# A change to a kernel

A Trainium2 kernel in Tile. Each change is traced through the code before it is run; then its result is given, and at the end why.

## The inputs

From the reference program:

~~~python
D_MODEL = 1024
BATCH = 1
SEQ = 256
DEPTH = 1
HEAD_DIM = 64
N_HEADS_FOX = 8
N_HEADS_MOBA = 8
FOX_WIDTH = N_HEADS_FOX * HEAD_DIM
MOBA_WIDTH = N_HEADS_MOBA * HEAD_DIM
MIX_WIDTH = FOX_WIDTH + MOBA_WIDTH
IN_WIDTH = 3 * FOX_WIDTH + 3 * MOBA_WIDTH + N_HEADS_FOX
Q_BLOCK = 128
MOBA_BLOCK = 256
MOBA_TOPK = 3
MOBA_Q_CHUNK = 64
NUM_BUCKETS = 32
MAX_DISTANCE = 128
N_EXPERTS = 32
TOP_K = 4
D_EXPERT = D_MODEL
SWIGLU_LIMIT = 7.0
SWIGLU_ALPHA = 1.702
EXPERT_ROW_BLOCK = 128
RMS_EPS = 1e-6
D_FF = 2816
F_GROUPS = 4
F_GROUP_CH = 128
F_WIDTH = F_GROUPS * F_GROUP_CH
DA_HEADS = 4
DA_HEAD_DIM = 64
DA_V_DIM = 2 * DA_HEAD_DIM
QK_WIDTH = DA_HEADS * 2 * DA_HEAD_DIM
V_WIDTH = DA_HEADS * DA_V_DIM
GATE_WIDTH = 2 * D_MODEL
IN_WIDTH_2 = F_WIDTH + 2 * QK_WIDTH + V_WIDTH + GATE_WIDTH
REL_BUCKETS = 32
REL_MAX_DIST = 128
NORM_EPS = 1e-6
SUBLN_EPS = 1e-5
_drawn_inputs = setup_inputs
def setup_inputs(seed=0):
    out = dict(first_inputs(seed))
    for name, value in second_inputs(seed + 1).items():
        if name != "x":
            out[name + "_2"] = value
    return out
def setup_inputs(seed=0):
    import zlib
    import numpy as np
    out = dict(_drawn_inputs(seed))
    spreads = {}
    factors = {'g_post_ffn': 3.39,
     'b_router': 2.841,
     'b_gate_up': 8.0,
     'b_down': 8.0,
     'ffn1_norm_2': 6.884,
     'mix_norm_2': 4.402,
     'lambda_q2_2': 37.52,
     'lambda_k2_2': 200.0,
     'subln_g_2': 179.325,
     'ffn2_norm_2': 29.562,
     'final_norm_2': 22.516,
     'rel_bias_2': 7.101,
     'lambda_k1_2': 4.118}
    for name, (base, spread) in spreads.items():
        noise = np.random.default_rng([zlib.crc32(name.encode()), seed]).standard_normal(out[name].shape)
        drawn = base * np.exp(spread * noise) if base else spread * noise
        out[name] = jnp.asarray(drawn.astype(out[name].dtype))
    for name, factor in factors.items():
        out[name] = (out[name] * factor).astype(out[name].dtype)
    return out
~~~

## The kernel

This version passes the check below. Parts that the changes do not touch are left out, as marked.

~~~python
import numpy as np
from contextlib import ExitStack
import concourse.bass as bass
import concourse.tile as tile
from concourse import mybir
import concourse._compat as _compat
def _quiet(msg, *args, **kwargs):
    pass
_compat.warn_once_per_call_stack = _quiet
_compat.log.warn_once_per_call_stack = _quiet
try:
    bass.log.warn_once_per_call_stack = _quiet
# ... lines 13 to 16 left out
BF = mybir.dt.bfloat16
# ... lines 18 to 22 left out
PSUM = bass.MemoryType.PSUM
AX = mybir.AxisListType
T, D, KD = 256, 1024, 8
NE, SL = 32, 64
# ... lines 27 to 39 left out
def _consts():
    p = np.arange(128)
    ident = np.eye(128)
    ones = np.ones((128, 128))
# ... lines 44 to 50 left out
    c1 = np.concatenate([ident, ones, iota, sel3, sel4], axis=1).astype(np.float32)
# ... lines 52 to 57 left out
    for g, (a, b) in enumerate(((0, 5), (2, 3), (1, 5), (2, 4))):
        r = slice(8 * g, 8 * g + 8)
# ... lines 60 to 78 left out
def build(tc, A, out, dbg=None):
# ... lines 80 to 83 left out
    keep = ctx.enter_context(tc.tile_pool(name="keep", bufs=1))
    rings = []
    def open_ring(n):
        cm = tc.tile_pool(name=f"ring{len(rings)}", bufs=1, reuse_waits="tile")
        rings.append({"pool": cm.__enter__(), "cm": cm, "slots": [None] * n})
# ... lines 89 to 101 left out
    ident, ones, iota, sel3 = c1[:, 0:128], c1[:, 128:256], c1[:, 256:384], c1[:, 384:416]
    sel4 = c1[:, 416:424]
    def V(name, j=None):
        a, b = _V[name]
        return vecs[:, a:b] if j is None else vecs[:, a + j:a + j + 1]
    plan = []
    def add(key, src, cols=4096, parts=128):
        plan.append((key, src, cols, parts))
# ... lines 110 to 118 left out
    for e in range(NE):
# ... lines 120 to 141 left out
    index = {it[0]: i for i, it in enumerate(plan)}
    tiles = {}
    state = {"issued": 0, "done": {}}
    first2 = index["ffn1", "gu", 0]
    last_e = index["gu", NE - 1, 0]
    second_e = index["dn", 1, 0]
    def fill():
        while state["issued"] < len(plan):
            i = state["issued"]
            key, src, cols, parts = plan[i]
            if src is None:
# ... lines 153 to 155 left out
            free = [(state["done"].get(c, 0) if c is not None else -1, r, n)
                    for r, rg in enumerate(rings[:1 if i >= first2 else 2 if i >= last_e else 4 if i >= second_e else 5])
                    for n, c in enumerate(rg["slots"]) if c is None or c in state["done"]]
# ... lines 159 to 181 left out
    def split(pool, src, shape, tag, bufs, pattern=None):
        hi = pool.tile(shape, F32R, name=tag + "h", bufs=bufs)
        lo = pool.tile(shape, F32R, name=tag + "l", bufs=bufs)
        nc.scalar.activation(hi, src, AF.Copy)
        nc.vector.tensor_tensor(lo, src, hi.bitcast(F32), op=OP.subtract)
        return hi, lo
    class Stream:
# ... lines 189 to 191 left out
        def _make(self, n):
            while self.made < min(n, len(self.pieces)):
                key, view, last = self.pieces[self.made]
# ... lines 195 to 204 left out
                nc.scalar.activation(dh, src, AF.Copy)
                nc.vector.tensor_tensor(dl, src, dh.bitcast(F32), op=OP.subtract)
                if last:
# ... lines 208 to 214 left out
        def ahead(self, n=None):
            self._make(self.used + (self.bufs - 1 if n is None else n))
    def cols(key, kk=KD, tiles_=4):
        out_ = []
        for j in range(tiles_):
            for h in range(kk // 4):
                out_.append((key, lambda c, j=j, h=h: c.rearrange("p (k n) -> p k n", k=kk)[
# ... lines 222 to 242 left out
    LNEXP = "natural_log_exp_and_others"
    nc.scalar.preload_act_table_set(LNEXP)
# ... lines 245 to 247 left out
    ps = fs.enter_context(tc.tile_pool(name="psa", bufs=2, space=PSUM))
    fp = ExitStack()
    pw = fp.enter_context(tc.tile_pool(name="pw", bufs=1, side="right"))
# ... lines 251 to 259 left out
    wr = keep.tile([128, KD, NE], F32, name="wr")
# ... lines 261 to 304 left out
    def ada_rows(j, r, tag="sc"):
# ... lines 306 to 312 left out
        if r == 0:
            ada_row[0] = pa.tile([128, 256], F32, name="row", bufs=1)
            nc.scalar.activation(ada_row[0], p, AF.Copy)
        else:
            nc.vector.tensor_add(ada_row[0], ada_row[0], p)
    def ada_sum(n, dst, b, row=None, tag="sc", bufs=2):
        row = ada_row.pop(0) if row is None else row
# ... lines 320 to 324 left out
    def sumsq_tile(pool, pst, src, k, n=KD, eng="act"):
        sq = pool.tile([128, T], F32, name="sq", bufs=3)
        nc.scalar.activation(sq, src, AF.Square)
        nc.tensor.matmul(pst, lhsT=ones, rhs=sq, start=(k == 0), stop=(k == n - 1), skip_group_check=True)
    pss = ps.tile([128, T], F32, name="sc", bufs=2)
    for k in range(KD):
        sumsq_tile(pa, pss, xT[:, k], k)
    ada_rows(0, 0)
    def newton():
        ada_cols(0, 0, 8)
        return pa.tile([128, T], F32, name="sq", bufs=3)
    rs = rstd_of(pa, pss, D, 1e-6, newton)
# ... lines 337 to 345 left out
    ws = Stream(pw, pieces, 4)
    first = [ps.tile([128, 2, T], F32, name="vv", bufs=2) for _ in range(2)]
    first += [ps.tile([128, 2, T], F32, name="mm") for _ in range(2)]
    def first_products(n, k):
        wh, wl = ws.get()
        for j in range(4):
            s = slice(128 * j, 128 * j + 128)
# ... lines 353 to 368 left out
    def high(k):
        ht[k] = pa.tile([128, T], F32, name="sq", bufs=3)
        nc.scalar.activation(ht[k], xr[:, k], AF.Identity, bias=mod[:, k:k + 1], scale=gm[:, k:k + 1])
        nc.scalar.activation(hh[:, k], ht[k], AF.Copy)
    def low(k):
        (nc.gpsimd if k else nc.vector).tensor_tensor(hl[:, k], ht.pop(k), hh[:, k].bitcast(F32), op=OP.subtract)
    def ahead(n):
        ws.ahead(min(n, 16 - ws.used))
    P = first_products
    seq = [(normed, 0), (normed, 1), (shift, 0), (scale, 0), (high, 0), (low, 0), (ahead, 1), (scale, 1), (high, 1),
           (low, 1), (ahead, 2)]
    seq += [(normed, k) for k in range(2, 6)] + [(ahead, 4), (P, 0, 0), (normed, 6), (normed, 7)]
    for q in range(4):
# ... lines 382 to 388 left out
        seq += [(P, 0, k + 1), (P, 1, k), (P, 1, k + 1), (ahead, 4)]
# ... lines 390 to 419 left out
    def proj_tile(st, p, bh, bl, kk=KD):
        for h in range(kk // 4):
            wh, wl = st.get()
            for i in range(4):
                k = 4 * h + i
                s = slice(128 * i, 128 * i + 128)
                mm3(p, wh[:, s], wl[:, s], bh[:, k], bl[:, k], k == 0, k == kk - 1)
            st.ahead()
    def proj_tok(st, p, bh, bl, between=None):
        for k in range(KD):
# ... lines 430 to 432 left out
            for tt in range(2):
                s = slice(128 * tt, 128 * tt + 128)
                mm3(p[tt], bh[:, k, s], bl[:, k, s], wh, wl, k == 0, k == KD - 1)
            st.ahead()
        return p
    bg = keep.tile([128, 3072], BF, name="bg")
    def expert_bias(i):
        b = chunk(("bexp",)) if i < 8 else None
        s, r = zip(*((slice(384 * j, 384 * j + 384), rest[:, 384 * (j % 4):384 * (j % 4) + 384])
                     for j in (i, i - 1, i - 3)))
        if i < 8:
            nc.scalar.activation(bg[0:96, s[0]], b[0:96, s[0]], AF.Copy)
            nc.gpsimd.tensor_tensor(r[0][0:64], b[0:64, s[0]], bg[0:64, s[0]], op=OP.subtract)
        if 1 <= i < 9:
            nc.scalar.activation(bg[0:64, s[1]], r[1][0:64], AF.Copy)
            nc.gpsimd.tensor_tensor(r[1][0:32], r[1][0:32], bg[0:32, s[1]], op=OP.subtract)
        if i >= 3:
            nc.vector.tensor_copy(bg[0:32, s[2]], r[2][0:32])
        if i == 7:
            release(("bexp",))
    def q_tile(n, j):
        p = ps.tile([128, T], F32, name="mm")
        proj_tile(ws, p, hh, hl)
        nc.scalar.activation(qT[n][:, j], p, AF.Copy, scale=0.125)
    def k_tile(n, j):
        p = ps.tile([128, T], F32, name="mm")
        proj_tile(ws, p, hh, hl)
        nc.vector.tensor_copy(kT[n][:, j], p)
    proj_out("a")
    for j in range(2):
        nc.vector.tensor_copy(kT["a"][:, 2 * j:2 * j + 2], first[2 + j])
        nc.scalar.activation(qT["a"][:, 2 * j:2 * j + 2], first[j], AF.Copy, scale=0.125)
    for j in range(4):
        nc.gpsimd.tensor_copy(wf[:, :, 8 * j:8 * j + 8], wf8)
    ws.ahead()
    pf = ps.tile([128, T], F32, name="mm")
    proj_tile(ws, pf, hh, hl)
    z = pf8.tile([32, T], F32, name="z")
    az = pa.tile([32, T], F32, name="sq", bufs=3)
# ... lines 472 to 480 left out
    def cum_of(hd):
        cum[hd] = pf8.tile([32, T], F32R, name="cumS", bufs=2)
        nc.scalar.activation(cum[hd], cum["A"], AF.Copy, scale=sel32[0:32, hd:hd + 1])
# ... lines 484 to 488 left out
    def forget_b():
# ... lines 490 to 492 left out
        hi = pa.tile([32, T], F32R, name="sq", bufs=3)
        lo = pa.tile([32, T], F32, name="sq", bufs=3)
        t = pa.tile([32, T], F32, name="sq", bufs=3)
        cum["A"] = pf8.tile([32, T], F32, name="z")
        nc.scalar.activation(hi, pc, AF.Copy)
# ... lines 498 to 510 left out
    for tt, p in enumerate(proj_tok(ws, [ps.tile([128, 512], F32, name="mm") for _ in range(2)], hh, hl, between)):
# ... lines 512 to 515 left out
    def scores(h):
# ... lines 517 to 525 left out
        for i, nk in enumerate((128, 256)):
            qs = slice(128 * i, 128 * i + 128)
# ... lines 528 to 532 left out
    def soft(h):
# ... lines 534 to 539 left out
        for i, (c0, c1_, b0) in enumerate(((0, 128, 128), (128, 384, 0))):
# ... lines 541 to 547 left out
    def trans(h):
# ... lines 549 to 553 left out
        if h % 2 or h > 7:
            nc.scalar.activation(st_[h], pt, AF.Copy)
        else:
            nc.vector.tensor_copy(st_[h], pt)
    def pv(h):
# ... lines 559 to 565 left out
        o = slice(64 * (h % 2), 64 * (h % 2) + 64)
# ... lines 567 to 574 left out
    def mixT(j, tag="sc", bufs=2):
# ... lines 576 to 579 left out
        nc.scalar.activation(mh[:, j], pt, AF.Copy)
        nc.vector.tensor_tensor(ml[:, j], pt, mh[:, j].bitcast(F32), op=OP.subtract)
    proj_out("b")
    for h in range(8):
# ... lines 584 to 600 left out
        if h < 2:
            for k in range(4 * h, 4 * h + 4):
                if k == 4 * h + 2:
                    soft(h)
                wh, wl = ws.get()
                for tt in range(2):
                    t_ = slice(128 * tt, 128 * tt + 128)
                    mm3(pvb[tt], hh[:, k, t_], hl[:, k, t_], wh, wl, k == 0, k == 7)
                ws.ahead()
# ... lines 610 to 633 left out
    def out_products(n):
        for _ in range(n):
            k, c, tt = units.pop(0)
            if tt == 0:
                piece[c] = ws.get()
            wh, wl = piece[c]
            s = slice(128 * tt, 128 * tt + 128)
            mm3(wacc[c, tt], mh[:, k, s], ml[:, k, s], wh, wl, k == 0, k == KD - 1)
            if tt == 1:
                ws.ahead()
# ... lines 644 to 646 left out
    def modulation():
# ... lines 648 to 652 left out
        gain_["w"] = pa.tile([128, KD, NE], F32, name="wrg")
# ... lines 654 to 656 left out
    def along(dst, col, tag="sc", bufs=2, cs=(0, 1)):
        for c in cs:
# ... lines 659 to 662 left out
            if dst[0] is None or c and dst[1] is None:
                dst[c] = p
            elif len(dst) == 2:
                nc.scalar.activation(dst[c], p, AF.Copy)
            else:
                for i in range(2):
                    nc.scalar.activation(dst[2 * c + i], p[:, 256 * i:256 * i + 256], AF.Copy)
# ... lines 670 to 679 left out
    for h in range(8, 17):
# ... lines 681 to 707 left out
        if h == 14:
            lgc = pa.tile([128, NE], F32, name="lgc")
            p = ps.tile([128, NE], F32, name="sc", bufs=2)
# ... lines 711 to 714 left out
        if h == 15:
            xt = pa.tile([128, 2, D], F32, name="qkb")
            nc.scalar.dma_start(xt, A["x"])
            lgk = keep.tile([128, KD, NE], F32, name="wr")
            xw = lgk[:, 4:6]
            p = logits_rows(slice(0, T), "sc", 2)
            r = pa.tile([128, T], F32, name="sq", bufs=3)
            nc.vector.tensor_copy(r, p)
        if h == 16:
            p = ps.tile([128, 2, NE], F32, name="sc", bufs=2)
# ... lines 725 to 748 left out
    def squares(tt, c, src):
        junk = pa.tile([128, 512], BF, name="row", bufs=1)
        nc.scalar.activation(junk, src, AF.Square, scale=1.0 / 32.0, accum_out=ssq[:, tt, c:c + 1])
# ... lines 752 to 763 left out
    def half(c):
        return slice(512 * c, 512 * c + 512)
# ... lines 766 to 775 left out
    def taken(tt, eng):
        for c in range(2):
            d, p = xT[:, 4 * c:4 * c + 4, 128 * tt:128 * tt + 128], flip.pop((tt, c))
            if eng[c] == "a":
                nc.scalar.activation(d, p, AF.Copy)
# ... lines 781 to 786 left out
    def gain_h2(tt):
        for i in range(4):
            s = slice(256 * i, 256 * i + 256)
            nc.gpsimd.tensor_mul(h2t[:, tt, s], xt[:, tt, s], gfb[i])
    gfb = [pa.tile([128, 256], F32, name="mix", bufs=4) for _ in range(4)]
    pl = ps.tile([128, 2, NE], F32, name="mix", bufs=1)
    posm = keep.tile([128, 2, NE], F32, name="posm")
    gate = keep.tile([128, 2, NE], F32, name="gate")
    cnt = keep.tile([1, NE + 1], I32, name="cnt")
# ... lines 796 to 799 left out
    lrow = pa.tile([128, T], F32, name="sq", bufs=3)
    def logits_of(tt):
        t = slice(128 * tt, 128 * tt + 128)
# ... lines 803 to 845 left out
    rows = [pa.tile([128, 256], F32, name="sq", bufs=3) for _ in range(2)]
    for i in range(2):
        nc.scalar.activation(rows[i], pa_[:, 256 * i:256 * i + 256], AF.Copy)
# ... lines 849 to 851 left out
    lr = pa.tile([128, 2, NE], F32, name="lr")
# ... lines 853 to 860 left out
    pp = ps.tile([128, 2, NE], F32, name="mm", bufs=2)
    nc.tensor.matmul(pp[:, 0], lhsT=strict, rhs=mk[:, 0], start=True, stop=True, skip_group_check=True)
    nc.tensor.matmul(pp[:, 1], lhsT=ones, rhs=mk[:, 0], start=True, stop=False, skip_group_check=True)
    nc.tensor.matmul(pp[:, 1], lhsT=strict, rhs=mk[:, 1], start=False, stop=True, skip_group_check=True)
    pcnt = ps.tile([1, NE], F32, name="mm", bufs=2)
    for tt in range(2):
        nc.tensor.matmul(pcnt, lhsT=ones[:, 0:1], rhs=mk[:, tt], start=(tt == 0), stop=(tt == 1))
# ... lines 868 to 876 left out
    nc.vector.tensor_copy(cnt[:, 0:NE], pcnt)
    nc.vector.tensor_reduce(cnt[:, NE:NE + 1], pcnt, axis=AX.X, op=OP.max)
# ... lines 879 to 897 left out
    xe = pe.tile([128, 4, 128], F32, name="xe", bufs=2)
    nc.scalar.activation(xe, p, AF.Copy)
    fs.close()
    ps = fm.enter_context(tc.tile_pool(name="pse", bufs=1, space=PSUM, reuse_waits="tile"))
    big = ExitStack()
    pacc = big.enter_context(tc.tile_pool(name="pacc", bufs=1, space=PSUM, side="right", reuse_waits="tile"))
    acc2 = [pacc.tile([128, 2, T], F32, name=f"acc{i}") for i in range(4)]
    acc = [acc2[k // 2][:, k % 2] for k in range(KD)]
    sel = pe.tile([128, NE], BF, name="sel")
    nc.vector.tensor_copy(sel, sel3)
    def slots(e, r, pair=None, S=None):
        z, nb = ("z", 1) if r else ("", 2)
        po = posm[:, :, e]
        if r:
            po = pe.tile([128, 2], F32, name="poz")
            nc.vector.tensor_scalar(po, posm[:, :, e], float(-(32 + SL * r)), None, op0=OP.add)
        made, S = S, pe.tile([128, 2, SL], F32, name="S" + z, bufs=nb) if S is None else S
        alone = r or e == NE - 1
        if alone or e % 2 == 0:
            pair = pe.tile([128, 2, 128], F32, name="Sg" + z, bufs=nb)
        c = slice(0, 128) if alone else slice(SL * (e % 2), SL * (e % 2) + SL)
        for tt in range(2):
            if made is None:
                nc.vector.tensor_scalar(S[:, tt], iota[:, 0:SL], po[:, tt:tt + 1], None, op0=OP.is_equal)
            nc.vector.tensor_scalar(pair[:, tt, c], iota[:, c], po[:, tt:tt + 1], gate[:, tt, e:e + 1],
                                    op0=OP.is_equal, op1=OP.mult)
        return S, pair
    def gather(S):
        p = ps.tile([128, 512], F32, name="rot", bufs=2)
        for tt in range(2):
            for h in range(2):
                nc.tensor.matmul(p[64 * h:64 * h + 64], lhsT=S[:, tt], rhs=h2t[:, tt, 512 * h:512 * h + 512],
                                 start=(tt == 0), stop=(tt == 1), skip_group_check=True)
        x = pe.tile([128, 512], F32, name="glu", bufs=1)
        nc.scalar.activation(x, p, AF.Copy)
        return x
    def gatherT(x, r=0):
        return actT(x, pl8.tile([128, 4, 128], F32, name="xez") if r else pe.tile([128, 4, 128], F32, name="xe", bufs=2))
    def sgT(Sg, r=0, n=128):
        p = ps.tile([128, T], F32, name="rot", bufs=2)
        for tt in range(2):
            nc.tensor.transpose(p[0:n, 128 * tt:128 * tt + 128], Sg[:, tt, 0:n], ident)
        s = pe.tile([128, T], F32, name="SgT" + ("z" if r else ""), bufs=1)
        nc.scalar.activation(s[0:n], p[0:n], AF.Copy)
        return s
    def again(src):
        w = pl8.tile([128, D], F32, name="wz", bufs=1)
        nc.sync.dma_start(w, src)
        return w
    def gate_up(e, xe, r=0, hook=None):
        pg = ps.tile([128, 512], F32, name="h", bufs=2)
        pl_ = ps.tile([128, 512], F32, name="h", bufs=2)
        lse = sel[0:96, e:e + 1].to_broadcast([96, SL])
        for j in range(4):
            w = None if r else chunk(("gu", e, j)).rearrange("p (k f) -> p k f", k=2)
            for i, p in enumerate((pg, pl_)):
                if j == 0:
                    for hf in range(2):
                        c = 1024 * i + 512 * hf
                        nc.tensor.matmul(p[64 * hf:64 * hf + 64], lhsT=lse, rhs=bg[0:96, c:c + 512], start=True,
                                         stop=False, skip_group_check=True)
                for kk in range(2):
                    k = 2 * j + kk
                    if r:
                        wk = again(A["w_gate_up"][e, 128 * k:128 * k + 128, 1024 * i:1024 * i + 1024])
                    else:
                        wk = w[:, kk, 1024 * i:1024 * i + 1024]
                    x = xe[:, k % 4, 64 * (k // 4):64 * (k // 4) + 64]
                    for hf in range(2):
                        nc.tensor.matmul(p[64 * hf:64 * hf + 64], lhsT=x, rhs=wk[:, 512 * hf:512 * hf + 512],
                                         start=False, stop=(k == KD - 1), skip_group_check=True)
            if hook:
                hook(j)
        g = pe.tile([128, 512], F32, name="glu", bufs=1)
        nc.vector.tensor_scalar(g, pg, 7.0, None, op0=OP.min)
        s = pe.tile([128, 512], F32, name="sig", bufs=1)
        nc.scalar.activation(s, g, AF.Sigmoid, scale=1.702)
        nc.vector.tensor_mul(s, g, s)
        l = pe.tile([128, 512], F32, name="yz" if r else "lin", bufs=1)
        for c in (slice(0, 256), slice(256, 512)):
            nc.vector.tensor_scalar(l[:, c], pl_[:, c], 7.0, -7.0, op0=OP.min, op1=OP.max)
            nc.vector.scalar_tensor_tensor(l[:, c], l[:, c], 1.0, s[:, c], op0=OP.add, op1=OP.mult)
        return l
    def actT(a, t=None):
        p = ps.tile([128, 4, 128], F32, name="rot", bufs=2)
        for j in range(4):
            nc.tensor.transpose(p[:, j], a[:, 128 * j:128 * j + 128], ident)
        if t is None:
            t = pe.tile([128, 4, 128], F32, name="aT", bufs=1)
        for j in (0, 2):
            nc.scalar.activation(t[:, j:j + 2], p[:, j:j + 2], AF.Copy)
        return t
# ... lines 990 to 999 stand in the diff
                if r:
                    wk = again(A["w_down"][e, 512 * c + 128 * j:512 * c + 128 * j + 128, :])
                else:
# ... lines 1003 to 1009 stand in the diff
            nc.scalar.activation(y, py, AF.Copy)
# ... lines 1011 to 1018 stand in the diff
        o = 64 * (e % 2)
        nc.scalar.activation(pair["y"][o:o + 64, 0:512], py[0:64], AF.Copy)
        nc.vector.tensor_copy(pair["y"][o:o + 64, 512:1024], py[64:128])
    pair = {}
    def combine2(s, n=128):
        y = pair["y"]
        for k in range(KD):
            nc.tensor.matmul(acc[k], lhsT=y[0:n, 128 * k:128 * k + 128], rhs=s[0:n], start=False, stop=False,
                             skip_group_check=True)
    def combine(y, s):
        for dd in range(4):
            for oh_ in range(2):
                nc.tensor.matmul(acc[4 * oh_ + dd], lhsT=y[64 * oh_:64 * oh_ + 64, 128 * dd:128 * dd + 128],
                                 rhs=s[64 * oh_:64 * oh_ + 64, :], start=False, stop=False, skip_group_check=True)
    def slots_q(e, n, shape, tag, g=None):
        po = pe.tile([128, 2], F32, name="poz", bufs=1)
        nc.vector.tensor_scalar(po, posm[:, :, e], -64.0, None, op0=OP.add)
        S = pe.tile(shape, F32, name=tag, bufs=1)
        for tt in range(2):
            nc.vector.tensor_scalar(S[:, tt, 0:32 * n].rearrange("p (g s) -> p g s", g=n),
                                    iota[:, None, 0:32].to_broadcast([128, n, 32]), po[:, tt:tt + 1],
                                    None if g is None else gate[:, tt, e:e + 1], op0=OP.is_equal,
                                    **({} if g is None else {"op1": OP.mult}))
        return S
    def gather_q(e, xe, p):
        S = slots_q(e, 1, [128, 2, SL], "Sz")
        for tt in range(2):
            for g in range(4):
                nc.tensor.matmul(p[32 * g:32 * g + 32, 0], lhsT=S[:, tt, 0:32], rhs=h2t[:, tt, T * g:T * g + T],
                                 start=(tt == 0), stop=(tt == 1), skip_group_check=True)
        x = pe.tile([128, T], F32, name="SgTz", bufs=1)
        nc.scalar.activation(x, p[:, 0], AF.Copy)
        for c in range(2):
            nc.tensor.transpose(p[:, 1, 128 * c:128 * c + 128], x[:, 128 * c:128 * c + 128], ident)
        nc.scalar.activation(xe, p[:, 1], AF.Copy)
    def gate_up_q(e, xe, p, ks):
        lse = sel[0:96, e:e + 1].to_broadcast([96, 32])
        for k in ks:
            w = chunk(("gu", e, max(k, 0) // 2)).rearrange("p (k f) -> p k f", k=2)
            for g in range(4):
                c = slice(512 * g, 512 * g + 512)
                if k < 0:
                    nc.tensor.matmul(p[32 * g:32 * g + 32], lhsT=lse, rhs=bg[0:96, c], start=True, stop=False,
                                     skip_group_check=True)
                else:
                    x = 128 * (k % 2) + 32 * (k // 2)
                    nc.tensor.matmul(p[32 * g:32 * g + 32], lhsT=xe[:, x:x + 32], rhs=w[:, k % 2, c], start=False,
                                     stop=(k == KD - 1), skip_group_check=True)
    def act_q(p, l):
        g = pe.tile([128, 512], F32, name="glu", bufs=1)[0:64]
        nc.vector.tensor_scalar(g, p[0:64], 7.0, None, op0=OP.min)
        s = pe.tile([128, 512], F32, name="sig", bufs=1)[0:64]
        nc.scalar.activation(s, g, AF.Sigmoid, scale=1.702)
        nc.vector.tensor_scalar(l, p[64:128], 7.0, -7.0, op0=OP.min, op1=OP.max)
        nc.vector.scalar_tensor_tensor(l, l, 1.0, g, op0=OP.add, op1=OP.mult)
        nc.vector.tensor_mul(l, l, s)
    def down_q(e, l):
        p = ps.tile([128, 4, 64], F32, name="rot", bufs=2)
        for j in range(4):
            nc.tensor.transpose(p[:, j], l[:, 128 * j:128 * j + 128], ident[0:64, 0:64])
        at = pe.tile([128, 4, 64], F32, name="aTq")
        nc.scalar.activation(at, p, AF.Copy)
        st = sgT(slots_q(e, 4, [128, 2, 128], "Sgz", 1), 1)
        p = ps.tile([128, 512], F32, name="h", bufs=2)
        lse = sel[0:96, e:e + 1].to_broadcast([96, 32])
        for o in range(2):
            nc.tensor.matmul(p[64 * o:64 * o + 32], lhsT=lse, rhs=bg[0:96, 2048 + 512 * o:2560 + 512 * o], start=True,
                             stop=False, skip_group_check=True)
        for j in range(4):
            for o in range(2):
                for c in range(2):
                    w = chunk(("dn", e, c)).rearrange("p (k f) -> p k f", k=4)
                    g = 64 * o + 32 * c
                    nc.tensor.matmul(p[g:g + 32], lhsT=at[:, j, 32 * c:32 * c + 32],
                                     rhs=w[:, j, 512 * o:512 * o + 512], start=(c == 1 and j == 0), stop=(j == 3),
                                     skip_group_check=True)
        y = pe.tile([128, 512], F32, name="yz", bufs=1)
        nc.scalar.activation(y, p, AF.Copy)
        return y, st
    bias2 = keep2.tile([128, 4, 2, T], F32, name="bias2")
    bscr = {}
    def buckets():
# ... lines 1101 to 1105 left out
        def hl(t, shape, nm):
            parts = []
            for i, (op, by) in enumerate(((OP.arith_shift_right, 12), (OP.bitwise_and, 4095))):
                ti = pl8.tile([128, 512], I32, name="aTz")[:, 0:shape[1]]
                nc.vector.tensor_scalar(ti, t, by, None, op0=op)
                if nm == "pk":
                    tf = pe.tile([128, 512], F32, name=("sig", "lin")[i], bufs=1)[:, 0:T]
# ... lines 1113 to 1115 left out
                parts.append(tf)
# ... lines 1117 to 1120 left out
        rel = pe.tile([128, 2, T], F32, name="glu", bufs=1)
# ... lines 1122 to 1127 left out
        nc.vector.scalar_tensor_tensor(n, rel, -1.0, rel, op0=OP.mult, op1=OP.max)
        nc.vector.tensor_scalar(bucket, rel, 0.0, 16.0, op0=OP.is_gt, op1=OP.mult)
        bscr["n"] = n
    def bucket_step(i):
        for th in BID_THR[3 * i:3 * i + 3]:
            nc.vector.scalar_tensor_tensor(bscr["b"], bscr["n"], float(th), bscr["b"], op0=OP.is_ge, op1=OP.add)
    def bias_step(b):
        m = pl8.tile([128, 2, T], U8, name="bm", bufs=1)
        nc.vector.tensor_scalar(m, bscr["b"], float(b), None, op0=OP.is_equal)
        for h in range(4):
            t0 = _V["rel_bias_2"][0] + 4 * b + h
            val = vecs[:, t0:t0 + 1]
            if b == 0:
                nc.vector.tensor_copy(bias2[:, h], val[:, :, None].to_broadcast([128, 2, T]))
            else:
                nc.vector.copy_predicated(bias2[:, h], m, val[:, :, None].to_broadcast([128, 2, T]))
    steps = [lambda i=i: bucket_step(i) for i in range(5)] + [lambda b=b: bias_step(b) for b in range(32)]
    def by_half(p):
        return p[0::2] + p[1::2]
    def ffn_pieces(n):
        gu_, dn_ = [], []
        for t in range(NFF):
            gu_.append([((n, "gu", t // 2), lambda c, t=t, i=i, h=h: c.rearrange("p (k n) -> p k n", k=KD)[
                :, 4 * h:4 * h + 4, 256 * i + 128 * (t % 2):256 * i + 128 * (t % 2) + 128],
                t % 2 == 1 and i == 1 and h == 1) for i in range(2) for h in range(2)])
            dn_.append([((n, "dn", t // 4), lambda c, t=t, h=h: c[:, 1024 * (t % 4) + 512 * h:
                                                                 1024 * (t % 4) + 512 * h + 512],
                         h == 1 and (t % 4 == 3 or t == NFF - 1)) for h in range(2)])
        out_ = by_half(gu_[0] + gu_[1])
        for t in range(2, NFF):
            out_ += gu_[t] + dn_[t - 2]
        a, b = dn_[NFF - 2:]
        return out_ + [a[0], b[0], a[1], b[1]]
    pieces = ffn_pieces("ffn1") + by_half(cols(("win2", 1))) + cols(("win2", 2)) + krows(("win2", 3), KD) \
        + krows(("win2", 0), KD)
    for j in (4, 5, 6, 7):
        pieces += cols(("win2", j))
    for j in range(KD):
        pieces += [cols(("wf",), 4, KD)[j], cols(("wa",), 4, KD)[j]]
    pieces += by_half(cols(("wout2", 0))) + cols(("wout2", 1)) + ffn_pieces("ffn2")
    def gates():
        for tt in range(2):
            nc.scalar.activation(gate[:, tt], lg[:, tt], AF.Exp, bias=nm2[:, tt:tt + 1])
            nc.vector.scalar_tensor_tensor(gate[:, tt], gate[:, tt], 1.0, mk[:, tt], op0=OP.mult, op1=OP.mult,
                                           accum_out=gs[:, tt:tt + 1])
        nc.vector.reciprocal(gs, gs)
        for tt in range(2):
            nc.vector.tensor_scalar(gate[:, tt], gate[:, tt], gs[:, tt:tt + 1], None, op0=OP.mult)
        dump("gate", gate)
    gates()
    S, Sg = slots(0, 0, None, S0)
    for i in range(4):
        nc.vector.memset(acc2[i], 0.0)
    pend = None
    fw = ExitStack()
    for e in range(NE):
        if e == 2:
            close_ring()
            pl8 = fm.enter_context(tc.tile_pool(name="pl8", bufs=1, side="right", reuse_waits="tile"))
            buckets()
        if e == NE - 1:
            close_ring()
            close_ring()
            pws = fw.enter_context(tc.tile_pool(name="pws", bufs=1, reuse_waits="tile"))
            ws = Stream(pws, pieces, 8)
        nxt = slots(e + 1, 0, Sg) if e + 1 < NE else None
        v = nc.values_load(cnt[0:1, e:e + 1], engines=[ET.PE, ET.Activation, ET.DVE], min_val=0, max_val=T,
                           skip_runtime_bounds_check_because="a count of at most 256 tokens")
        xq = pe.tile([128, T], F32, name="xq")
        lq = pe.tile([64, 512], F32, name="lq")
        ahead = {}
        def further(ks):
            with tc.If(v > SL):
                if ks[0] < 0:
                    gather_q(e, xq, ahead["gq"])
                gate_up_q(e, xq, ahead["pq"], ks)
                if ks[-1] == KD - 1:
                    act_q(ahead["pq"], lq)
        def hook(j):
            if j == 1 and nxt and e > 2:
# ... lines 1208 to 1213 stand in the diff
            if e > 2 and j == 2:
                further(range(-1, 6))
                for c in range(3):
                    release(("gu", e, c))
            if e < 3 and j < 3:
                further(range(-1 if j == 0 else 2 * j, 2 * j + 2))
                release(("gu", e, j))
        a = gate_up(e, xe, 0, hook)
        further(range(6, 8))
        release(("gu", e, 3))
# ... lines 1224 to 1238 stand in the diff
        last = down(e, at)
        with tc.If(v > SL):
            combine(*down_q(e, lq))
        for j in range(2):
            release(("dn", e, j))
        if nxt:
            Sg = nxt[1]
        for _ in range(2):
            if steps and e >= 2:
                steps.pop(0)()
    full = [ET.PE, ET.Activation, ET.DVE, ET.SP]
    why = "a count of at most 256 tokens"
    v = nc.values_load(cnt[0:1, NE:NE + 1], engines=full, min_val=0, max_val=T, skip_runtime_bounds_check_because=why)
    with tc.If(v > 32 + SL):
        for e in range(NE):
            v = nc.values_load(cnt[0:1, e:e + 1], engines=full, min_val=0, max_val=T,
                               skip_runtime_bounds_check_because=why)
            with ExitStack() as st:
                for r in range(1, 4):
                    st.enter_context(tc.If(v > 32 + SL * r))
# ... lines 1259 to 1281 stand in the diff
    nc.scalar.activation(rs_y, v, AF.Ln)
    nc.scalar.activation(rs_y, rs_y, AF.Exp, scale=-0.5)
    dump("bias2", bias2)
    fm.close()
    fb = ExitStack()
    pb2 = fb.enter_context(tc.tile_pool(name="pb2", bufs=1, side="right", reuse_waits="tile"))
    pg = fb.enter_context(tc.tile_pool(name="pg", bufs=1, space=PSUM, reuse_waits="tile"))
    def begin(xh, xl, g, make_x, add):
        sums = None
        p = [pg.tile([128, 2, T], F32, name="gu", bufs=3) for _ in range(2)]
        pss = pg.tile([128, T], F32, name="ss", bufs=1)
        w = []
        def products(k):
            if k % 4 == 0:
                w[:] = [ws.get() for _ in range(4)]
            s = slice(128 * (k % 4), 128 * (k % 4) + 128)
            for t in range(4):
                mm3(p[t // 2][:, t % 2], w[t][0][:, s], w[t][1][:, s], xh[:, k], xl[:, k], k == 0 and t % 2 == 0,
                    k == KD - 1)
        for k in range(KD + 2):
            if k < KD:
                make_x(k)
                if not add and k in (1, 3, 4):
                    ws.ahead({1: 4, 3: 2, 4: 4}[k])
                nc.scalar.activation(xh[:, k], xT[:, k], AF.Copy, scale=V(g, k))
                if k % 2:
                    sq = pb2.tile([128, 2, T], F32, name="sq", bufs=2)
                    nc.scalar.activation(sq, xT[:, k - 1:k + 1], AF.Square)
            if k > 1:
                nc.vector.scalar_tensor_tensor(xl[:, k - 2], xT[:, k - 2], V(g, k - 2), xh[:, k - 2].bitcast(F32),
                                               op0=OP.mult, op1=OP.subtract)
            if k < KD and k % 2 and add:
                if k > 1:
                    nc.vector.tensor_add(sq, sq, sums)
                sums = sq
            if not add:
                if k > 1:
                    products(k - 2)
                if k % 2 and k > 1:
                    for i in range(2):
                        nc.tensor.matmul(pss, lhsT=ones, rhs=sums[:, i], start=(k + i == 3), stop=(k + i == KD + 2),
                                         skip_group_check=True)
                if k % 2:
                    sums = sq
                if k in (5, 7):
                    ws.ahead(4)
        if add:
            for k in range(KD):
                products(k)
                if k in (3, 5):
                    ws.ahead(4)
            for i in range(2):
                nc.tensor.matmul(pss, lhsT=ones, rhs=sums[:, i], start=(i == 0), stop=(i == 1), skip_group_check=True)
        nc.scalar.preload_act_table_set(LNEXP)
        r = rstd_of(pb2, pss, D, 1e-6)
        ws.ahead()
        return p, r
    pf_now = None
    def half_down(pd, k):
        nc.vector.scalar_tensor_tensor(xT[:, k], pd[k], 0.5, xT[:, k], op0=OP.mult, op1=OP.add)
    def ffn(n, g, make_x, add):
        nonlocal pf_now
        fx = ExitStack()
        pf_now = pf_ = fx.enter_context(tc.tile_pool(name="pf" + n, bufs=1, side="right", reuse_waits="tile"))
        xhl = rings[1]["pool"].tile([128, 4096], F32R, name="ring0")
        xh, xl = (xhl[:, i:i + 2048].rearrange("p (k t) -> p k t", k=KD) for i in (0, 2048))
        first, r = begin(xh, xl, g, make_x, add)
        big.close()
        pd = big.enter_context(tc.tile_pool(name="pd" + n, bufs=1, space=PSUM, side="right",
                                            reuse_waits="tile"))
        pd = [pd.tile([128, 2, T], F32, name=f"pd{i}") for i in range(4)]
        pd = [pd[j // 2][:, j % 2] for j in range(KD)]
        act = {}
        def gu(t):
            p = pg.tile([128, 2, T], F32, name="gu", bufs=3)
            for i in range(2):
                proj_tile(ws, p[:, i], xh, xl)
            evac(t, p)
        def evac(t, p):
            a = pf_.tile([128, 2, T], F32, name="a", bufs=2)
# ... lines 1362 to 1366 left out
        def dn(ts):
            for h in range(2):
                w = [ws.get() for _ in ts]
                if len(ts) > 1 and h == 1:
                    ws.ahead(6)
                for i in range(4):
                    j = 4 * h + i
                    c = slice(128 * i, 128 * i + 128)
                    for t, (wh, wl) in zip(ts, w):
                        mm3(pd[j], wh[:, c], wl[:, c], *act[t], t == 0 and j % 2 == 0, t == NFF - 1)
                if len(ts) == 1:
                    ws.ahead()
# ... lines 1379 to 1386 left out
    def mixer(make_x):
# ... lines 1388 to 1394 left out
        dft = keep.tile([128, 1536], F32, name="bg")
# ... lines 1396 to 1412 left out
        sig = held[1][:, :].rearrange("p (k i t) -> p k i t", k=KD, i=2)
        def pt(evac):
            p = pg.tile([128, 2, T], F32, name="gu", bufs=3)[:, 0]
            proj_tile(ws, p, xh, xl)
            evac(p)
        def ptok(dst):
            p = [pg.tile([128, 512], F32, name="gu", bufs=3) for _ in range(2)]
            for tt, p in enumerate(proj_tok(ws, p, xh, xl)):
                nc.scalar.activation(dst[:, tt], p, AF.Copy, scale=rt[:, tt:tt + 1])
# ... lines 1422 to 1424 left out
        def sc2(h, qt):
# ... lines 1426 to 1432 left out
            for m in range(2):
# ... lines 1434 to 1437 left out
                pr.append(s)
# ... lines 1439 to 1446 left out
        def pa(h):
            p = ps_.tile([128, 2, T], F32, name="at", bufs=1)
# ... lines 1449 to 1453 left out
            nc.scalar.activation(at_[h], p, AF.Copy)
        def pb(h):
# ... lines 1456 to 1460 left out
            sq = pb2.tile([128, 2, T], F32, name="sq", bufs=2)[:, 0]
            nc.scalar.activation(sq, po, AF.Square)
            o = pmx.tile([128, T], F32, name="o", bufs=2)
            nc.vector.tensor_scalar(o, po, sub, None, op0=OP.mult)
            o_[h] = (o, sq)
        def pc(h):
            o, sq = o_.pop(h)
            po = pg.tile([128, T], F32, name="ss", bufs=1)
            nc.tensor.matmul(po, lhsT=ones, rhs=sq, start=True, stop=True, skip_group_check=True)
            ro = rstd_of(pmx, po, 128, 1e-5)
            nc.vector.tensor_mul(o, o, ro)
            nc.scalar.activation(oh[:, h], o, AF.Copy)
# ... lines 1473 to 1475 left out
        def fa(g):
            c = dft
            p = ps_.tile([128, 2, T], F32, name="at", bufs=1)
# ... lines 1479 to 1484 left out
            nc.scalar.activation(at_[g], p, AF.Copy)
        def fb(g):
# ... lines 1487 to 1491 left out
            nc.scalar.activation(yh[:, g], po, AF.Copy)
# ... lines 1493 to 1495 left out
        def gate(j):
            side, nt = j // 8, j % 8
            pt(lambda p: nc.vector.tensor_mul(sig[:, nt, side], p, r))
        def sigmoid(j):
            nc.scalar.activation(sig[:, j % 8, j // 8], sig[:, j % 8, j // 8], AF.Sigmoid)
# ... lines 1501 to 1506 left out
        prt = ps_.tile([128, 2, T], F32, name="at", bufs=1)
# ... lines 1508 to 1531 left out
        def split_merged(nt):
            m = ms[nt]
            nc.scalar.activation(gh[:, nt], m[:, 0], AF.Copy)
            nc.gpsimd.tensor_tensor(gl[:, nt], m[:, 0], gh[:, nt].bitcast(F32), op=OP.subtract)
        for nt in range(KD):
            p = pg.tile([128, 2, T], F32, name="gu", bufs=3)
            proj_tile(ws, p[:, 0], yh, yl, 4)
            proj_tile(ws, p[:, 1], oh, ol, 4)
            m = pmx.tile([128, 2, T], F32, name="atT", bufs=2)
            nc.vector.tensor_tensor(m, p, sig[:, nt], op=OP.mult)
            (nc.vector if nt == KD - 1 else nc.gpsimd).tensor_add(m[:, 0], m[:, 0], m[:, 1])
            ms.append(m)
# ... lines 1544 to 1549 left out
    def post_moe(k):
# ... lines 1551 to 1553 left out
        nc.vector.scalar_tensor_tensor(t, acc[k], gtf[:, k:k + 1], rs_y, op0=OP.mult, op1=OP.mult)
# ... lines 1555 to 1558 left out
    def out_proj(k):
        if k == 0:
            pp = [pg.tile([128, 2, T], F32, name="gu", bufs=3) for _ in range(2)]
            for t in range(4):
                po[t] = pp[t // 2][:, t % 2]
                wh, wl = ws.get()
                for i in range(4):
                    s = slice(128 * i, 128 * i + 128)
                    mm3(po[t], wh[:, s], wl[:, s], gh[:, i], gl[:, i], i == 0 and t % 2 == 0, False)
                ws.ahead()
        if k < 4:
            wh, wl = ws.get()
            for i in range(4):
                s = slice(128 * i, 128 * i + 128)
                mm3(po[k], wh[:, s], wl[:, s], gh[:, 4 + i], gl[:, 4 + i], False, i == 3)
            ws.ahead()
        else:
            po[k] = pg.tile([128, 2, T], F32, name="gu", bufs=3)[:, 0]
            proj_tile(ws, po[k], gh, gl)
        nc.vector.tensor_add(xT[:, k], po[k], xT[:, k])
    pd = ffn("ffn2", "ffn2_norm_2", out_proj, True)
    nc.scalar.preload_act_table_set(LNEXP)
    sums = None
    xg = pb2.tile([128, KD, T], F32, name="big_h")
    for k in range(KD):
        half_down(pd, k)
        if k % 2:
            sq = pb2.tile([128, 2, T], F32, name="sq", bufs=2)
            nc.scalar.activation(sq, xT[:, k - 1:k + 1], AF.Square)
            if k > 1:
                nc.vector.tensor_add(sq, sq, sums)
            sums = sq
    pss = pg.tile([128, T], F32, name="ss", bufs=1)
    for i in range(2):
        nc.tensor.matmul(pss, lhsT=ones, rhs=sums[:, i], start=(i == 0), stop=(i == 1), skip_group_check=True)
    for k in range(KD):
        nc.scalar.activation(xg[:, k], xT[:, k], AF.Copy, scale=V("final_norm_2", k))
    rs = rstd_of(pb2, pss, D, 1e-6, lambda: pb2.tile([128, 2, T], F32, name="sq", bufs=2)[:, 0])
# ... lines 1597 to 1613 left out
def _layout(inp):
# ... lines 1615 to 1642 left out
    a["w_router"] = np.ascontiguousarray(f["w_router"][0].reshape(KD, 128, NE).transpose(1, 0, 2))
# ... lines 1644 to 1671 left out
~~~

## The check

Each version is built for the chip and then run in the instruction-level simulator with its race detector on. The run must end, and the outputs must be finite and agree with the reference within bounds. A version can fail by a data race, a semaphore race, a deadlock, NaN or inf, wrong values, a read of memory that it has not written, or a refusal by the build. The simulator fills memory that was never written with NaN and refuses most reads of bytes that still belong to an earlier tile. Tile gives a tile its slot at its first write; tiles of one tag take their slots in the order in which the code first writes them, while other ready work may be reordered; a deadlock over slots is found when the kernel is built.

## Change 1, to the kernel above

~~~diff
--- before.py
+++ after.py
@@ -990,10 +990,13 @@
     def down(e, at, r=0):
         py = ps.tile([128, 512], F32, name="h", bufs=2)
         lse = sel[0:96, e:e + 1].to_broadcast([96, SL])
+        def part(w, oh_):
+            if e == NE - 1 and not r:
+                return w.rearrange("p (a b f) -> p b a f", b=2, f=128)[:, oh_]
+            return w[:, 512 * oh_:512 * oh_ + 512]
         for oh_ in range(2):
-            c = 2048 + 512 * oh_
-            nc.tensor.matmul(py[64 * oh_:64 * oh_ + 64], lhsT=lse, rhs=bg[0:96, c:c + 512], start=True, stop=False,
-                             skip_group_check=True)
+            nc.tensor.matmul(py[64 * oh_:64 * oh_ + 64], lhsT=lse, rhs=part(bg[0:96, 2048:3072], oh_), start=True,
+                             stop=False, skip_group_check=True)
         for c in range(2):
             w = None if r else chunk(("dn", e, c)).rearrange("p (k f) -> p k f", k=4)
             for j in range(4):
@@ -1003,7 +1006,7 @@
                     wk = w[:, j]
                 for oh_ in range(2):
                     nc.tensor.matmul(py[64 * oh_:64 * oh_ + 64], lhsT=at[:, j, 64 * c:64 * c + 64],
-                                     rhs=wk[:, 512 * oh_:512 * oh_ + 512], start=False, stop=(c == 1 and j == 3),
+                                     rhs=part(wk, oh_), start=False, stop=(c == 1 and j == 3),
                                      skip_group_check=True)
         if r:
             y = pe.tile([128, 512], F32, name="yz", bufs=1)
@@ -1011,8 +1014,8 @@
             return y
         if e == NE - 1:
             y = pe.tile([128, D], F32, name="y", bufs=1)
-            nc.scalar.activation(y[:, 0:256], py[:, 0:256], AF.Copy)
-            nc.vector.tensor_copy(y[:, 256:512], py[:, 256:512])
+            for c in (slice(0, 128), slice(128, 512)):
+                nc.vector.tensor_copy(y[:, c], py[:, c])
             return y
         if e % 2 == 0:
             pair["y"] = pe.tile([128, D], F32, name="y", bufs=1)
@@ -1208,6 +1211,8 @@
                 ahead["x"] = gather(nxt[0])
             if j == 2 and nxt and e > 2:
                 ahead["xe"] = gatherT(ahead["x"])
+            if e == NE - 1 and j == 1:
+                combine2(pend, 64)
             if j == (2 if e > 2 else 0):
                 ahead["gq"] = ps.tile([128, 2, T], F32, name="rot", bufs=2)
                 ahead["pq"] = ps.tile([128, 512], F32, name="rot", bufs=2)
@@ -1224,15 +1229,13 @@
         if e < 3:
             ahead["x"] = gather(nxt[0])
         xe = ahead.get("xe")
-        if pend is not None:
-            combine2(pend, 64 if e == NE - 1 else 128)
+        if pend is not None and e < NE - 1:
+            combine2(pend)
             pend = None
         if e % 2:
             pend = sgT(Sg)
         elif e == NE - 2:
             pend = sgT(Sg, 0, 64)
-        if e == NE - 1:
-            nc.scalar.preload_act_table_set(LNEXP)
         at = actT(a)
         if e < 3:
             xe = gatherT(ahead["x"])
@@ -1259,23 +1262,26 @@
                     S, Sz = slots(e, r)
                     az = actT(gate_up(e, gatherT(gather(S), r), r), pl8.tile([128, 512], F32, name="aTz")[:, :].rearrange("p (a b) -> p a b", a=4))
                     combine(down(e, az, r), sgT(Sz, r))
+    nc.scalar.preload_act_table_set(LNEXP)
     pss = ps.tile([128, T], F32, name="rot", bufs=2)
     sums = []
-    for dd in range(4):
-        for h in range(2):
-            nc.tensor.matmul(acc[4 * h + dd], lhsT=last[64 * h:64 * h + 64, 128 * dd:128 * dd + 128],
-                             rhs=pend[64 * h:64 * h + 64, :], start=False, stop=True, skip_group_check=True)
-        if dd % 2:
-            for i in (dd // 2, 2 + dd // 2):
-                sq = pe.tile([128, 512], F32, name=("sig", "xe", "glu", "xe")[i], bufs=1 + i % 2)[:, :].rearrange(
-                    "p (i t) -> p i t", i=2)
-                nc.scalar.activation(sq, acc2[i], AF.Square)
-                sums.append(sq)
-    for n, sq in enumerate(sums):
+    for k in range(KD):
+        h = slice(64 * (k % 2), 64 * (k % 2) + 64)
+        nc.tensor.matmul(acc[k], lhsT=last[h, 128 * (k // 2):128 * (k // 2) + 128], rhs=pend[h, :], start=False,
+                         stop=True, skip_group_check=True)
+        if k % 2:
+            sq = pe.tile([128, 512], F32, name="sig" if k < 2 else "xe", bufs=1 if k < 2 else 2)[:, :].rearrange(
+                "p (i t) -> p i t", i=2)
+            nc.scalar.activation(sq, acc2[k // 2], AF.Square)
+            if 1 < k < KD - 1:
+                nc.vector.tensor_add(sq, sq, sums)
+            if k < KD - 1:
+                sums = sq
+    for n, q in enumerate((sums, sq)):
         for i in range(2):
-            nc.tensor.matmul(pss, lhsT=ones, rhs=sq[:, i], start=(n + i == 0), stop=(n + i == 4),
+            nc.tensor.matmul(pss, lhsT=ones, rhs=q[:, i], start=(n + i == 0), stop=(n + i == 2),
                              skip_group_check=True)
-    ws.ahead(3)
+    ws.ahead(2)
     rs_y = keep.tile([128, KD, T], F32, name="bias8")[:, 0]
     v = pe.tile([128, 512], F32, name="lin", bufs=1)[:, 0:T]
     nc.vector.tensor_scalar(v, pss, 1.0 / D, 1e-6, op0=OP.mult, op1=OP.add)
~~~

### Trace

1. Hunks in order.
 - `down`: a new `part` permutes the `rhs` columns (bias from `bg`, weights from `wk`) for e = 31 with r = 0. It writes `py`, tag "h".
 - e = 31 evacuation: both copies of `py` into `y` now run on VectorE, columns 0:128 and 128:512.
 - `hook`: `combine2(pend, 64)` at e = 31, j = 1. It reads `pair["y"]` and the "SgT" tile and writes all `acc` banks.
 - Loop body: the late `combine2` is skipped at e = 31, and the table preload is removed.
 - Tail: the preload now follows the runtime block; the last combine goes by k; squares use tags "sig", "xe", "xe", "xe"; there are two tensor adds and four `pss` matmuls; `ws.ahead(2)`.

2. Does the permutation give the right output columns? `part` splits 1024 columns as (a b f), b = 2, f = 128, and picks b = oh_. Half oh_ of `py` at columns 128a holds model block 2a + oh_. The tail reads `last[h, 128*(k//2) : …]` with half k % 2, so the block is 2(k//2) + k % 2 = k. For k = 0, 5, 7 this gives half 0 block 0, half 1 column 256 block 5, half 1 column 384 block 7. Bias and weights use the same `part`, so the values agree.

3. Do other callers of `down` see the new layout? The overflow path calls `down(e, az, r)` with r from 1 to 3; `not r` is false, so the old 512-column halves stay, matching `combine`. `down_q` has its own `512 * o` slices. Neither is touched.

4. Is the operand legal? The `rhs` is [96 or 128, 4, 128], with partitions in dim 0 and steps 256 and 1 in the free dims; that is 512 moving columns into one 2 KiB bank. The output is written as [64, 512] and the `rhs` as three dims; element counts match. Whether the builder compares shapes beyond that is not visible, and no fault is rested on it.

5. Does `combine2(pend, 64)` in the hook have its data? At e = 30, `pend = sgT(Sg, 0, 64)` writes `s[0:64]`, and `down(30)` writes `pair["y"][0:64]` in both column halves. The call reads exactly `y[0:64]` and `s[0:64]`. `hook` only reads `pend`, so the closure finds the enclosing variable. At e = 31 the guard `e < NE - 1` prevents a second combine.

6. Can the early combine deadlock over slots? "SgT" and "y" have one slot each. The new `sgT(Sg)` at e = 31 and the new `y` both come after the reading combine in code order, and that combine waits only on work from e = 30. No cycle forms. For e < 31, `combine2(pend)` keeps the default n = 128, as before.

7. The evacuation copies cover columns 0:512 of all 128 partitions; the tail reads only columns up to 511. Both copies are on one engine, reading the bank after its accumulation. Every byte read is written.

8. The preload: the overflow block runs `AF.Sigmoid` through `gate_up`. Loading the Ln/Exp set after that block, ahead of `nc.scalar.activation(rs_y, v, AF.Ln)`, is the better place. The removed preload carried no data.

9. Squares by hand. k = 1: tag "sig", no add, sums = it. k = 3: "xe" slot, add "sig", sums = it. k = 5: the other "xe" slot, add the k = 3 tile, sums = it. k = 7: the third "xe" tile needs the slot of k = 3, whose last reader is the add at k = 5, already issued. k = 7 is not added and `sums` stays at k = 5. The `pss` loop takes (sums, sq): n + i = 0, 1, 1, 2, one start and one stop. The total covers all four banks.

10. Which banks and array rows does the tail use? `acc[k] = acc2[k // 2][:, k % 2]`, and each `acc2` tile is 2 × 256 × 4 = 2048 bytes, one bank. `h = slice(64 * (k % 2), …)` is the contraction slice of both operands: K = 64 starting at partition 0 for even k and 64 for odd k, so two different row tiles. Output covers 128 partitions, all four quadrants.
 - k = 0: row tile 0, bank of `acc2[0]`, bytes 0:1024.
 - k = 1: row tile 64, same bank, bytes 1024:2048.
 - k = 4, 5: both in `acc2[2]`; k = 6, 7: both in `acc2[3]`.

11. Does anything order the two of a pair? They are adjacent on TensorE, and both need the same first copy `y[:, 0:128]`, so nothing falls between k = 0 and k = 1. The Trainium skill's PSUM page says that different row tiles may not access one bank at the same time and software must synchronise them; measured, this raises a collision at four or more fp32 columns per matmul, here 256. The tensor engine page says that matmuls in distinct row groups run concurrently, starting about 4 ns apart; completing in order does not keep their writes apart. Tile gives two TensorE instructions queue order only and names exactly this case as not covered. Disjoint columns do not help, since the conflict is by bank and quadrant.

12. How did the old tail stand? It paired `acc[dd]` with `acc[4 + dd]`: for dd = 0, `acc2[0]` with row tile 0, then `acc2[2]` with row tile 64. Each bank received only one row tile in that loop. `combine` keeps the same split. The change removes that separation, and no line replaces it.

13. Remaining: `ws.ahead(2)` merely makes fewer pieces early. `v`'s "lin" tile is as before.

14. Weighing: layout, slots, sums and table order close. The one open fault is the tail's pairs of matmuls from row tiles 0 and 64 into one `acc2` bank, first met at k = 0 and 1 and unordered on every schedule. It should show as a PSUM bank conflict. The doubt is whether the race detector models two TensorE row tiles; if it does not, the arithmetic is right and the version would pass.

Verdict before the run: it fails with a data race (chance of passing: 36 in 100).

### Result

The version failed with a data race.

~~~text
PsumBankConflict: PSUM bank conflict (core 0): PE WRITE(acc0_2200) and the earlier PE WRITE(acc0_2200) both use PSUM bank 4, partitions 0-31, and nothing orders them: the earlier instruction is PE instruction #3715 and engine PE is only synchronized with PE instructions through #3714. PSUM collision: two Tensor Engine matmuls from different row tiles (stationary operands at SBUF partitions 0 and 64, tiling mode 64x128) write the same PSUM bank quadrant (partitions 0-127 and 0-127) without ordering. The PE array runs different row tiles of one tiling mode concurrently; on trn2 this is NRT error 1004 (PSUM_COLLISION) at 4 or more fp32 columns per matmul and silently wrong sums at 1-2 columns.
Prior Instruction I-25743 :  PE Matmult wait:S[DVE_49]>=1180 out=[dt.float32@acc0_2200_set:[[512, 128], [1, 256]]] in=[dt.float32@SgT_9909_set:[[256, 64], [1, 256]], dt.float32@y_9938_set:[[1024, 64], [1, 128]]] start_tensor_calc=False stop_tensor_calc=True tile_size=(64, 128) tile_position=(0, 0) 
Current Instruction I-25744 :  PE Matmult out=[dt.float32@acc0_2200_set+256:[[512, 128], [1, 256]]] in=[dt.float32@SgT_9909_set+16384:[[256, 64], [1, 256]], dt.float32@y_9938_set+65536:[[1024, 64], [1, 128]]] start_tensor_calc=False stop_tensor_calc=True tile_size=(64, 128) tile_position=(64, 0)  update:S[PE_49]+=2
~~~

## Trying a fix

Steps 10 and 11 found this fault: I-25743 is k = 0, stationary at partition 0, and I-25744 is k = 1, at partition 64; both write `acc0_2200`, bank 4. PE #3715 is unordered before the second. Each `acc2` pair must come from one row tile, so `part` must split by 256 columns.

~~~diff
--- before.py
+++ after.py
@@ -993,5 +993,5 @@
         def part(w, oh_):
             if e == NE - 1 and not r:
-                return w.rearrange("p (a b f) -> p b a f", b=2, f=128)[:, oh_]
+                return w.rearrange("p (a b f) -> p b a f", b=2, f=256)[:, oh_]
             return w[:, 512 * oh_:512 * oh_ + 512]
         for oh_ in range(2):
@@ -1267,7 +1267,8 @@
     sums = []
     for k in range(KD):
-        h = slice(64 * (k % 2), 64 * (k % 2) + 64)
-        nc.tensor.matmul(acc[k], lhsT=last[h, 128 * (k // 2):128 * (k // 2) + 128], rhs=pend[h, :], start=False,
-                         stop=True, skip_group_check=True)
+        h = slice(64 * (k // 2 % 2), 64 * (k // 2 % 2) + 64)
+        c = 256 * (k // 4) + 128 * (k % 2)
+        nc.tensor.matmul(acc[k], lhsT=last[h, c:c + 128], rhs=pend[h, :], start=False, stop=True,
+                         skip_group_check=True)
         if k % 2:
             sq = pe.tile([128, 512], F32, name="sig" if k < 2 else "xe", bufs=1 if k < 2 else 2)[:, :].rearrange(
~~~

Half b at column 256a + 128i now holds block 4a + 2b + i, which the tail reads for that k. Banks `acc2[0]` to `acc2[3]` take row tiles 0, 64, 0, 64, one each, in unchanged bank order. Bias and weights share `part`, and no memory is added. k = 1 also needs the second copy of `y`. The remaining risk is an unordered earlier `combine` from the other row tile, though the message shows PE synchronized through #3714. Chance of passing: 88 in 100.

The patched version passed the check.

The run confirms that one row tile per bank in the tail satisfies the check; the patched version was not run on a chip. `combine` still writes `acc2[1]` from row tile 0 and `acc2[2]` from row tile 64, the opposite of the new tail. The printed lines do not show what orders it before the tail, so for that pairing the pass speaks only for the branches that the run took. The patch cures the fault and keeps the order by k. It gives up that the first pair needs only the first copy; widening `slice(0, 128)` to 256 columns would restore that. "Each `acc2` pair must come from one row tile" is too strong: an ordering between the two would also do.

## Why change 1 failed

The rule that decides the case comes from the message and from the PSUM page of the Trainium skill: two row tiles of one tiling mode may not write one bank in the same quadrants unless something orders them. Before the change, the removed loop took the row tile from `h` and the bank from `acc[4 * h + dd]`, so row tile and bank changed together.

A chip is not safe from it either: the skill records error 1004 at 4 or more fp32 columns per matmul, though this kernel was not run on one.

The trace in hindsight. The forecast before the first run was right. Step 11 decided it, from the slices and banks counted in step 10; step 12 saw what the removed loop had kept apart. The message settles the doubt in step 14 by modelling row tiles. The pairs k = 2 and 3, 4 and 5, 6 and 7 had the same form but are not named in it; the patched version changes them too. Step 4 left open whether the builder accepts the permuted operand; the build reached simulation, so it does.

To carry over. When a change re-slices the contraction partitions of matmuls, list start partition, tiling mode, output bank and output quadrants for every two of them that nothing orders, neighbours first: different row tiles of one tiling mode into one PSUM bank and quadrant need an ordering, and Tile adds none beyond queue order between two TensorE instructions that write one tile.
